# A change to a kernel

A Trainium2 kernel in raw Bass. Each change is traced through the code before it is run; then its result is given, and at the end why.

## The inputs

From the reference program:

~~~python
D_MODEL = 1024
BATCH = 1
SEQ = 256
DEPTH = 2
ROPE_THETA = 10000.0
NORM_EPS = 1e-6
QBLK = 128
NEG = -1e30
A_HEADS = 6
A_HEAD_DIM = 64
A_CONFIGS = ((128, 1), (512, 4), (2048, 16))
B_HEADS = 6
B_NOPE = 64
B_ROPE = 32
B_V = 64
B_Q_LORA = 384
B_KV_LORA = 128
C_HEADS = 4
C_QK = 32
C_V = 2 * C_QK
C_SUBLN_EPS = 1e-5
A_WIDTH = A_HEADS * A_HEAD_DIM
B_WIDTH = B_HEADS * B_V
C_WIDTH = C_HEADS * C_V
MIX_WIDTH = A_WIDTH + B_WIDTH + C_WIDTH
IN_SPLITS = (A_WIDTH, A_WIDTH, A_WIDTH,
             B_Q_LORA, B_KV_LORA, B_ROPE,
             C_HEADS * 2 * C_QK, C_HEADS * 2 * C_QK, C_WIDTH)
IN_COLS = int(sum(IN_SPLITS))
D_FF = 4 * D_MODEL
DEPTH_2 = 4
N_MIXERS = 3
N_RET = len(range(0, DEPTH_2, N_MIXERS))
N_CF = len(range(1, DEPTH_2, N_MIXERS))
N_SC = len(range(2, DEPTH_2, N_MIXERS))
RET_HEADS = 4
RET_DK = D_MODEL // RET_HEADS
RET_VDIM = 2 * D_MODEL
RET_DV = RET_VDIM // RET_HEADS
RET_CHUNK = 128
RET_IN = 2 * D_MODEL + 2 * RET_VDIM
ROPE_BASE = 10000.0
def setup_inputs(seed=0):
    out = dict(first_inputs(seed))
    for name, value in second_inputs(seed + 1).items():
        if name != "x":
            out[name + "_2"] = value
    return out
def setup_inputs(seed=0):
    import zlib
    import numpy as np
    out = dict(_drawn_inputs(seed))
    spreads = {}
    factors = {'mla_q_norm_g': 7.759,
     'mla_kv_norm_g': 3.167,
     'cf_b_pw1_2': 6.71,
     'cf_b_dw_2': 3.241,
     'cf_ln_b_2': 7.594,
     'cf_b_pw2_2': 4.181}
    for name, (base, spread) in spreads.items():
        noise = np.random.default_rng([zlib.crc32(name.encode()), seed]).standard_normal(out[name].shape)
        drawn = base * np.exp(spread * noise) if base else spread * noise
        out[name] = jnp.asarray(drawn.astype(out[name].dtype))
    for name, factor in factors.items():
        out[name] = (out[name] * factor).astype(out[name].dtype)
    return out
~~~

## The kernel

This version passes the check below. Parts that the changes do not touch are left out, as marked.

~~~python
from contextlib import ExitStack
import math
import concourse.bass as bass
from concourse import mybir
F32 = mybir.dt.float32
F32R = mybir.dt.float32r
I32 = mybir.dt.int32
ALU = mybir.AluOpType
ACT = mybir.ActivationFunctionType
AX = mybir.AxisListType
P = 128
D = 1024
S = 256
# ... lines 14 to 17 left out
AH, AD = 6, 64
BH, BN, BR, BV = 6, 64, 32, 64
BQ, BKV = 384, 128
CH, CQ, CV = 4, 32, 64
# ... lines 22 to 57 left out
C_MAPS = 2 * CH
B_END = C_MAPS + BH
MAPS = B_END + AH
B_ORDER, A_ORDER = (2, 3, 4, 5, 0, 1), (0, 1, 4, 5, 2, 3)
BLOCKS = 2 + BH + AH // 2
SETS = CH + BH + AH
STAGES, TURN_C = MAPS + 4, 15
# ... lines 65 to 85 left out
        self.sem = sem
        self.base = [sum(incs.get(k, 0) for k, _ in SECTIONS[:i]) for i in range(len(SECTIONS) + 1)]
    def at(self, sec, n):
        v = n + self.base[sec.index]
        return max(v, 0) if isinstance(v, int) else v
class Chain:
    def __init__(self, eng, sem):
        self.eng, self.sem, self.n = eng, sem, 0
# ... lines 94 to 100 left out
def build(nc, a, out):
    ctx = ExitStack()
    with ctx:
# ... lines 104 to 129 left out
        ps = ctx.enter_context(nc.psum_tensor("ps", [P, 8, 512], F32))
# ... lines 131 to 145 left out
        qb = region(o, NT, BH, BQD)
        kb = region(o + NT * BH * BQD, NT, BH, BQD)
        vb = region(o + 2 * NT * BH * BQD, NT, BH, BV)
        mixed = region(8000, NT, CH * CV)
        sm = region(8512, 4, 384)
        qkT = region(10048, 2, 512)
# ... lines 152 to 220 left out
        evac_v = Stage(sem("evac_v"), {"attn": 6})
# ... lines 222 to 242 left out
        kv_second = Stage(sem("kv_second"), {"attn": 1})
# ... lines 244 to 251 left out
        scores_ready = Stage(sem("scores_ready"), {"attn": MAPS})
        max_ready = Stage(sem("max_ready"), {"attn": MAPS})
        probs_ready = Stage(sem("probs_ready"), {"attn": MAPS})
        norm_done = Stage(sem("norm_done"), {"attn": MAPS})
# ... lines 256 to 258 left out
        pv_ready = Stage(sem("pv_ready"), {"attn": CH + (BH + AH) // 2})
        pv_sb = Stage(sem("pv_sb"), {"attn": CH})
# ... lines 261 to 305 left out
        halves_ready = sem("halves_ready")
        vec_step, pool_step, act_step = sem("vec_step"), sem("pool_step"), sem("act_step")
        stored = sem("stored")
        sections = [Section(i) for i in range(len(SECTIONS))]
        pairs = [(sections[i - 1] if i else None, sec) for i, sec in enumerate(sections)]
        def gain(name, index, c):
            r = ROWS[name] + index
            return gcol[:, c, r:r + 1]
        def xT_bank(sec, c, t):
            if sec.index == 0 and t == 1:
                return ps[:, 2 + c // 4, c % 4 * P:(c % 4 + 1) * P]
            return ps[:, 4 + c // 2, c % 2 * S + t * P:c % 2 * S + (t + 1) * P]
        def xT_at(sec, t, c):
            return 8 * (c // 4) + 4 * t + c % 4 + 1 if sec.index == 0 else 8 * t + c + 1
        def up_bank(k):
            return 6 - 2 * (k % 2)
        def norm_gain(sec, c):
            return first_g[:, c:c + 1] if sec.index == 0 else gain(*norm_of(sec), c)
        def before_cf(sec):
            return sec.index + 1 < len(sections) and sections[sec.index + 1].kind == "cf"
        def half_step(v, k):
            return v[:, k % 2, :, k // 2 * P:(k // 2 + 1) * P]
        def z_pair(j):
            return z_odd if j % 2 else z_even
        def conv_at(c, h=0):
            return c + 1 - (c > VEC_CHUNK) + 3 * h
        def two(v):
            return v.rearrange("p (a b) -> p a b", a=2)
        def map_at(s):
            return s if 0 <= s < MAPS else None
        def block_of(m):
            return m // 4 if m < C_MAPS else m - C_MAPS + 2 if m < B_END else 2 + BH + (m - B_END) // 2
        def first_of_block(m):
            return m % 4 == 0 if m < C_MAPS else m < B_END or (m - B_END) % 2 == 0
        def block_at(s):
            m = map_at(s)
            if m is not None and m >= C_MAPS and first_of_block(m):
                return m
            return {0: 0, 3: 4}.get(s)
        def last_of_block(b):
            return 4 * b + 3 if b < 2 else C_MAPS + b - 2 if b < 2 + BH else B_END + 2 * (b - 2 - BH) + 1
        def block_cols(b):
            if b < 2:
                return pr[:, :, QC0 + b * P:QC0 + (b + 1) * P], pr[:, :, KC0 + b * P:KC0 + (b + 1) * P], P
            if b < 2 + BH:
                h = B_ORDER[b - 2]
                return qb[:, :, h, :], kb[:, :, h, :], BQD
            h = A_ORDER[2 * (b - 2 - BH)]
            return pr[:, :, QA + h * AD:QA + (h + 2) * AD], pr[:, :, KA + h * AD:KA + (h + 2) * AD], P
        def rows_of(m):
            if m < C_MAPS:
                return slice(CQ * (m % 4), CQ * (m % 4 + 1))
            return slice(0, BQD) if m < B_END else slice(AD * ((m - B_END) % 2), AD * ((m - B_END) % 2 + 1))
        def scale_of(m):
            return (CQ if m < C_MAPS else BQD if m < B_END else AD) ** -0.5
# ... lines 361 to 369 stand in the diff
            return m // 2 if m < C_MAPS else m - CH
        def slot_of(m):
            return (m - 1) % 4 if m < C_MAPS and m % 2 == 1 else m % 4
        def value_of(e):
            if e < CH:
                return pr[:, :, VC0 + e * CV:VC0 + (e + 1) * CV]
            if e < CH + BH:
                return vb[:, :, B_ORDER[e - CH], :]
            h = A_ORDER[e - CH - BH]
            return pr[:, :, VA + h * AD:VA + (h + 1) * AD]
        def pv_of(e):
            return e if e < CH else CH + (e - CH) // 2
        def pair_out(i):
            if i < CH + 2:
                return u_h[:, 1, i - CH, :], u_l[:, 1, i - CH, :]
            if i < CH + 5:
                c = {CH + 2: 1, CH + 3: 2, CH + 4: 0}[i]
                return v_h[:, c, :], v_l[:, c, :]
            return u_h[:, 0, 1, :], u_l[:, 0, 1, :]
        def norm_of(sec):
            return (("ln1", sec.layer) if sec.kind == "attn" else ("ln2", sec.layer) if sec.kind in ("mlp1", "mlpf")
                    else ("norm", 4 * sec.layer + (2 if sec.kind == "mlp2" else 0)))
        def row_load(name, src, n=D):
            r = ROWS[name]
            return rows[r:r + src.shape[0], 0:n], src, rows_in
        gn = a["ret_gn_g_2"].rearrange("l (h n) -> (l h) n", n=D)
        row_loads = [row_load("ln1", a["ln1_g"]), row_load("ln2", a["ln2_g"]),
                     row_load("norm", a["norm_g_2"].rearrange("l r n -> (l r) n")), row_load("gn", gn),
                     row_load("bpw1", a["cf_b_pw1_2"].rearrange("l (h n) -> (l h) n", n=D)), row_load("wdw", a["cf_w_dw_2"][0]),
                     row_load("bdw", a["cf_b_dw_2"]), row_load("lng", a["cf_ln_g_2"]), row_load("lnb", a["cf_ln_b_2"]),
                     row_load("wconv", a["sc_w_conv_2"][0]), row_load("qn", a["mla_q_norm_g"], BQ),
                     row_load("kvn", a["mla_kv_norm_g"], BKV), row_load("subg", a["diff_subln_g"], CV),
                     (rows[ROWS["subg"]:ROWS["subg"] + DEPTH1, CV:2 * CV], a["diff_subln_g"], rows_in)]
        def tiles_of(sec):
            l = sec.layer
            if sec.kind in ("mlp1", "mlpf", "mlp2"):
                first = sec.kind != "mlp2"
                w_up = (a["w_up"] if first else a["mlp_w1_2"])[l].rearrange("(c p) n -> p c n", p=P)
                downs = list(down_tiles((a["w_down"] if first else a["mlp_w2_2"])[l], FF))
                for k in range(STEPS + 2):
                    if k < STEPS:
                        yield w_up[:, :, k * 256:(k + 1) * 256]
                    if 2 <= k < STEPS:
                        yield downs[k - 2]
                    elif k >= STEPS:
                        yield downs[k - 2]
            elif sec.kind == "attn":
                w = a["w_in"][l].rearrange("(h c p) n -> h p c n", h=2, p=P)
                for g in GROUPS[:3]:
                    for h in range(2):
                        yield w[h, :, :, 512 * g:min(512 * g + 512, IN_COLS)]
                yield a["mla_w_uq"][l].rearrange("(c p) n -> p c n", p=P)
                yield a["mla_w_ukv"][l].rearrange("(c p) n -> p c n", p=P)
                for g in GROUPS[3:]:
# ... lines 424 to 427 left out
            elif sec.kind == "ret":
# ... lines 429 to 440 left out
            elif sec.kind == "cf":
# ... lines 442 to 446 left out
            elif sec.kind == "sc":
# ... lines 448 to 522 left out
        def _(pe):
# ... lines 524 to 535 left out
            def keep_busy(bank, n):
                for _ in range(n):
                    pe.matmul(ps[:, bank, 0:S], ident[:], masks[:, 0, 0:S], start=True, stop=True)
            def feed_x(prev, sec, t):
                if t == 1 and sec.index > 0:
                    pe.wait_ge(xT_lo.sem, xT_lo.at(sec, KC))
                for h in range(2):
                    if prev is not None:
# ... lines 544 to 557 left out
            def wide_part(sec, c, t, kc, n, wsl, bank, off, start, stop):
                slot = sec.slot(c)
                pe.wait_ge(xT_lo.sem, xT_lo.at(sec, xT_at(sec, t, kc)))
                return three(ps[:, bank, off:off + n], xT_h[:, kc, t * P:(t + 1) * P], xT_l[:, kc, t * P:(t + 1) * P],
                             w_hi[:, slot, wsl], w_lo[:, slot, wsl], start, stop)
            def very_first_group(sec):
# ... lines 564 to 586 left out
                for h, t in ((0, 1), (1, 0), (1, 1)):
                    for kl in range(4):
                        if (h, t, kl) == (0, 1, 0):
                            turn_first(sec, 0, 1)
                        elif (h, t, kl) == (0, 1, 2):
# ... lines 592 to 660 left out
            def up(sec, bank, c, between=None):
                slot = tile_ready(sec, c)
                for f in range(2):
                    if f == 1 and between:
                        between()
                    for kc in range(KC):
                        wsl = slice(kc * 256 + f * P, kc * 256 + (f + 1) * P)
                        ins = three(ps[:, bank, f * S:(f + 1) * S], w_hi[:, slot, wsl], w_lo[:, slot, wsl],
                                    xT_h[:, kc, :], xT_l[:, kc, :], kc == 0, kc == KC - 1)
                ins.then_inc(used[slot], 1)
            def up_halves(sec, k, c, between=None):
                slot = high_ready(sec, c)
                for f in range(2):
                    if f == 1 and between:
                        between()
                    bank = up_bank(k) + f
                    def high(kc):
                        wsl = slice(kc * 256 + f * P, kc * 256 + (f + 1) * P)
                        return pe.matmul(ps[:, bank, :], w_hi[:, slot, wsl], xT[:, kc, :, :].rearrange("p a b -> p (a b)"),
# ... lines 680 to 684 left out
                    for kc in range(KC):
                        wsl = slice(kc * 256 + f * P, kc * 256 + (f + 1) * P)
                        pe.matmul(ps[:, bank, 0:S], w_lo[:, slot, wsl], xT_h[:, kc, :], start=False, stop=False)
# ... lines 688 to 705 left out
            def last_downs(sec, k, c, then, late=False):
                if sec.kind == "ret":
                    parts = [(i, t, h) for t in range(NT) for i, h in (((0, 0), (0, 1), (1, 0), (1, 1)) if t == 0 else ((0, 0), (1, 0), (0, 1), (1, 1)))]
                elif late:
# ... lines 710 to 712 left out
                for i, t, h in parts:
# ... lines 714 to 725 left out
                    elif i == 1:
# ... lines 727 to 742 left out
                        pe.wait_ge(sum_done.sem, sum_done.at(sec, k - 3))
                    up_halves(sec, k, 2 * k - 2)
                    down(sec, k - 2, 2 * k - 1)
                last_downs(sec, STEPS - 2, 30, then)
            def attn(prev, sec, then):
                first_group(prev, sec)
                def turn_rows():
                    pe.wait_ge(rows_in, 16 * len(row_loads))
                    for c in range(KC):
                        n = ROWS_AT[c]
                        ins = pe.transpose(ps[:, 6 + c // 4, (c % 4) * P:(c % 4) * P + n], rows[0:n, c * P:(c + 1) * P], ident[0:n, 0:n])
                    ins.then_inc(rowsT, 1)
                def latents():
                    pe.wait_ge(evac_a.sem, evac_a.at(sec, 2))
                    pe.wait_ge(evac_v.sem, evac_v.at(sec, 2))
                    for b in range(2):
                        for j in range(2):
                            for t in range(NT):
                                c0 = CQ0 + (2 * b + j) * P
                                ins = pe.transpose(ps[:, 4 + b, j * S + t * P:j * S + (t + 1) * P],
                                                   pr[:, t, c0:c0 + P], ident[:])
                        ins.then_inc(lat_T.sem, 1)
                for p in range(1, 3):
                    if p == 2:
                        pe.wait_ge(evac_a.sem, evac_a.at(sec, 1))
                        pe.wait_ge(evac_v.sem, evac_v.at(sec, 1))
                    n = min(512, IN_COLS - 512 * GROUPS[p])
                    wide(sec, 2 * p, n, 0, 2 * (p % 2))
                    if sec.index == 0 and p == 1:
                        turn_rows()
                    if p == 2:
                        latents()
                    wide(sec, 2 * p + 1, n, 1, 2 * (p % 2))
                pe.wait_ge(lat_lo.sem, lat_lo.at(sec, 4))
                slot = tile_ready(sec, UQ)
                n, half = BH * BQD, BH * BQD // 2
                for t in range(NT):
                    for h in range(2):
                        for c in range(BQ // P):
                            wsl = slice(c * n + h * half, c * n + (h + 1) * half)
                            tok = slice(t * P, (t + 1) * P)
                            ins = three(ps[:, (2, 6)[t] + h, 0:half], u_h[:, c // 2, c % 2, tok], u_l[:, c // 2, c % 2, tok],
                                        w_hi[:, slot, wsl], w_lo[:, slot, wsl], c == 0, c == BQ // P - 1)
                    if t == 0:
                        ins.then_inc(uq_ready.sem, 1)
                    else:
                        ins.then_inc(used[slot], 1)
                def turn_block(m):
                    b = block_of(m)
                    q, k, d = block_cols(b)
                    if b == 0:
                        pe.wait_ge(rope_c.sem, rope_c.at(sec, 1))
                    if b == 2:
                        pe.wait_ge(rope_b.sem, rope_b.at(sec, 1))
                        pe.wait_ge(kv_first.sem, kv_first.at(sec, 1))
                        pe.wait_ge(kv_second.sem, kv_second.at(sec, 1))
                    if b == 2 + BH:
                        pe.wait_ge(rope_a.sem, rope_a.at(sec, 1))
                    if b == 3 + BH:
                        pe.wait_ge(rope_a_late.sem, rope_a_late.at(sec, 1))
                        pe.wait_ge(feed_lo.sem, feed_lo.at(sec, C_FED))
                    pe.wait_ge(qkT_sb.sem, qkT_sb.at(sec, b))
                    for j, v in enumerate((q, k)):
                        for t in range(NT):
                            ins = pe.transpose(ps[0:d, 4, j * S + t * P:j * S + (t + 1) * P], v[:, t, :], ident[:])
                    ins.then_inc(qkT_ready.sem, 1)
# ... lines 809 to 830 stand in the diff
                def turn_probs(m):
                    e = set_of(m)
                    pe.wait_ge(norm_done.sem, norm_done.at(sec, m + 1))
                    if e > 0:
                        pT_copied(e - 1)
                    else:
                        pe.wait_ge(kv_second.sem, kv_second.at(sec, 1))
                    for j in range(3):
                        ins = pe.transpose(ps[:, 6, j * P:(j + 1) * P], sm[:, slot_of(m), j * P:(j + 1) * P], ident[:])
                    ins.then_inc(pT_ready.sem, 1)
                def values_c(e):
                    pT_copied(e)
                    pe.wait_ge(pv_sb.sem, pv_sb.at(sec, e))
                    v = value_of(e)
                    pe.matmul(ps[:, 7, 0:64], pT[:, e % 3, 0:P], v[:, 0, :], start=True, stop=True)
                    pe.matmul(ps[:, 7, 64:128], pT[:, e % 3, P:2 * P], v[:, 0, :], start=True, stop=False)
                    pe.matmul(ps[:, 7, 64:128], pT[:, e % 3, 2 * P:3 * P], v[:, 1, :], start=False, stop=True).then_inc(pv_ready.sem, 1)
                def values_pair(e):
                    i = pv_of(e)
                    pT_copied(e - 1)
                    pT_copied(e)
                    if i == CH:
                        pe.wait_ge(pv_sb.sem, pv_sb.at(sec, CH))
                    else:
                        pe.wait_ge(feed_lo.sem, feed_lo.at(sec, FED[i - 1]))
                    for k in range(2):
                        for o in range(2):
                            v = value_of(e - 1 + o)
                            cols = slice(k * P, S)
                            ins = pe.matmul(ps[64 * o:64 * o + 64, 7, cols], v[:, k, :], pT[:, (e - 1 + o) % 3, 2 * k * P:2 * P + k * P],
                                            start=k == 0, stop=k == 1)
                    ins.then_inc(pv_ready.sem, 1)
                def latent_values():
                    slot = tile_ready(sec, UKV)
                    half = BH * (BN + BV) // 2
                    for t in range(NT):
                        if t == 0:
                            pe.wait_ge(evac_a.sem, evac_a.at(sec, 3))
                            pe.wait_ge(evac_v.sem, evac_v.at(sec, 3))
                        else:
                            pe.wait_ge(q_half.sem, q_half.at(sec, 2))
                        for h in range(2):
                            wsl = slice(h * half, (h + 1) * half)
                            tok = slice(t * P, (t + 1) * P)
                            ins = three(ps[:, (0, 6)[t] + h, 0:half], u_h[:, 1, 1, tok], u_l[:, 1, 1, tok],
                                        w_hi[:, slot, wsl], w_lo[:, slot, wsl], True, True)
                        if t == 0:
                            ins.then_inc(ukv_ready.sem, 1)
                        else:
                            ins.then_inc(used[slot], 1)
                def wide_chunk(c, h, bank0, kl):
                    slot = tile_ready(sec, c)
                    for t in range(NT):
                        ins = wide_part(sec, c, t, 4 * h + kl, 512, slice(kl * 512, (kl + 1) * 512), bank0 + t, 0,
                                        h == 0 and kl == 0, h == 1 and kl == 3)
                    if kl == 3:
                        ins.then_inc(used[slot], 1)
                def late_chunk(i):
                    for kc in (2 * (i % 4), 2 * (i % 4) + 1):
                        c, first = LATE_TILE + kc // 4, kc % 4 * 512 + 256 * (i // 4)
                        slot = tile_ready(sec, c)
                        for t in range(NT):
                            ins = wide_part(sec, c, t, kc, 256, slice(first, first + 256), 2 * (i // 4) + t, 0, kc == 0, kc == KC - 1)
                        if i >= 4 and kc % 4 == 3:
                            ins.then_inc(used[slot], 1)
                        elif i == 3 and kc == KC - 1:
                            ins.then_inc(late_k.sem, 1)
                def out_chunk(k, i):
                    slot = tile_ready(sec, OUT_TILE + k)
                    t, cc = i // 2, i % 2
                    if k == 0 and cc == 0:
                        n = 5 + t
                        pe.wait_ge(evac_a.sem, evac_a.at(sec, n))
                        pe.wait_ge(evac_v.sem, evac_v.at(sec, n))
                    for h in range(2):
                        ins = out_part(slot, u_h[:, k, cc, :], u_l[:, k, cc, :], cc, t, h, k == 0 and cc == 0, False)
                    if i == 3:
                        ins.then_inc(used[slot], 1)
                def turn_c():
                    pe.wait_ge(sub_done.sem, sub_done.at(sec, 1))
                    pe.wait_ge(qkT_sb.sem, qkT_sb.at(sec, 3 + BH))
                    for j in range(2):
                        for t in range(NT):
                            ins = pe.transpose(ps[:, 4, j * S + t * P:j * S + (t + 1) * P], mixed[:, t, j * P:(j + 1) * P], ident[:])
                    ins.then_inc(feed_T.sem, 1)
                def filler(s):
                    if s < 8:
                        if s == 0:
                            pe.wait_ge(q_half.sem, q_half.at(sec, 1))
                        wide_chunk(MID_TILE + s // 4, s // 4, 2, s % 4)
# ... lines 921 to 926 stand in the diff
                        late_chunk(s - 8)
                    elif s < 24:
                        pe.wait_ge(feed_lo.sem, feed_lo.at(sec, C_FED if s < 20 else B23_B45_FED))
                        out_chunk((s - 16) // 4, s % 4)
                latent_values()
                for s in range(STAGES):
                    if block_at(s) is not None:
                        turn_block(block_at(s))
# ... lines 935 to 951 stand in the diff
                        if e < CH:
                            values_c(e)
                        elif e % 2:
                            values_pair(e)
                    filler(s)
                slots = [tile_ready(sec, OUT_TILE + 2), tile_ready(sec, OUT_TILE + 3)]
                def late_out(k, cc, t, h, stop=False):
                    i, c = ((0, 1), (2, None))[k][cc], cc
                    lh, ll = (u_h[:, 0, 1, :], u_l[:, 0, 1, :]) if i is None else (v_h[:, i, :], v_l[:, i, :])
                    return out_part(slots[k], lh, ll, c, t, h, False, stop)
                pe.wait_ge(feed_lo.sem, feed_lo.at(sec, A45_FED))
                for h in range(2):
                    late_out(0, 0, 0, h)
                    late_out(0, 1, 0, h)
                    late_out(1, 0, 0, h)
                pe.wait_ge(feed_lo.sem, feed_lo.at(sec, A23_FED))
                for h in range(2):
                    late_out(1, 1, 0, h, True).then_inc(acc_ready.sem, 1)
                for h in range(2):
                    late_out(0, 0, 1, h)
                    ins = late_out(0, 1, 1, h)
                    if h == 1:
                        ins.then_inc(used[slots[0]], 1)
                        then(False)
                    late_out(1, 0, 1, h)
                    ins = late_out(1, 1, 1, h, True)
                    if h == 0:
                        ins.then_inc(acc_ready.sem, 1)
                    else:
                        ins.then_inc(used[slots[1]], 1)
                then(True)
            def ret(prev, sec, then):
                def half_group(c, h, bank0):
                    wide(sec, c, 512, h, bank0)
                def pv(h):
                    pe.wait_ge(value_lo.sem, value_lo.at(sec, h + 1))
                    pe.wait_ge(decayed_lo.sem, decayed_lo.at(sec, h + 1))
                    if h >= 2:
                        pe.wait_ge(y_normed.sem, y_normed.at(sec, h - 1))
                    b, i = 4 + 2 * (h % 2), h % 2
                    three(ps[:, b, :], rS_h[:, i, 0:P], rS_l[:, i, 0:P], rv_h[:, 0, :], rv_l[:, 0, :], True, True)
                    three(ps[:, b + 1, :], rS_h[:, i, P:S], rS_l[:, i, P:S], rv_h[:, 0, :], rv_l[:, 0, :], True, False)
                    three(ps[:, b + 1, :], rS_h[:, i, S:S + P], rS_l[:, i, S:S + P], rv_h[:, 1, :], rv_l[:, 1, :], False,
                          True).then_inc(ret_pv.sem, 1)
                def scores(h):
                    pe.wait_ge(rope_done.sem, rope_done.at(sec, 2 * h + 2))
                    for kt in range(2):
                        for c in range(2):
                            cq, ck = 2 * h + c, 8 + 2 * h + c
                            dst = ps[:, h, 0:S] if kt == 0 else ps[:, h, S:S + P]
                            ins = pe.matmul(dst, rqkT[:, ck, kt * P:(kt + 1) * P], rqkT[:, cq, kt * P:S], start=c == 0, stop=c == 1)
                    ins.then_inc(ret_scores.sem, 1)
                first_group(prev, sec)
                half_group(2, 0, 2)
# ... lines 1006 to 1015 left out
                for n in range(2 * RH):
# ... lines 1017 to 1019 left out
                    if n in (3, 5, 7):
                        if n == 3:
                            pe.wait_ge(evac_a.sem, evac_a.at(sec, 3))
                        scores((n - 3) // 2)
                pe.wait_ge(ret_decayed.sem, ret_decayed.at(sec, 2))
                half_group(14, 0, 0)
                scores(3)
# ... lines 1027 to 1040 left out
                def turn_y(k, bank):
                    pe.wait_ge(y_gated.sem, y_gated.at(sec, k // 2 + 1))
                    for c in range(2):
                        for t in range(NT):
                            ins = pe.transpose(ps[:, bank, c * S + t * P:c * S + (t + 1) * P],
# ... lines 1046 to 1067 left out
            def cf(prev, sec, then):
# ... lines 1069 to 1071 left out
                def conv(c, tok=slice(0, S)):
                    bank = c % 4
# ... lines 1074 to 1077 left out
                    elif c >= 4 and c - 4 != VEC_CHUNK:
# ... lines 1079 to 1085 left out
                    for r in reversed(range(TAP_SETS)):
                        first = max(tok.start, 4 * (TAP_SETS - 2 - r))
                        for g in range(4):
                            ins = pe.matmul(ps[32 * g:32 * g + 32, bank, first:tok.stop], tap_w[:, g, c, r, :],
# ... lines 1090 to 1129 left out
                def out_half(t, k):
# ... lines 1131 to 1144 left out
                    elif k < 3:
# ... lines 1146 to 1205 left out
        def _(act):
# ... lines 1207 to 1232 left out
            def sum_added(prev, t):
                if prev.kind in POST.split():
                    for h in range(2):
# ... lines 1236 to 1240 left out
                        elif b < 3:
# ... lines 1242 to 1251 left out
            def sum_x(prev, sec, t):
                if prev is not None:
# ... lines 1254 to 1285 left out
            def begin(prev, sec):
                if prev is None:
                    opening(sec)
                    return
                for t in range(NT):
                    if not (prev.kind == "cf" and t == 0):
                        sum_added(prev, t)
                    if sec is None:
# ... lines 1294 to 1298 left out
                if sec is None:
# ... lines 1300 to 1306 left out
                elif sec.kind in ("cf", "sc"):
# ... lines 1308 to 1352 left out
            def attn(prev, sec):
# ... lines 1354 to 1365 left out
                act.wait_ge(evac_v.sem, evac_v.at(sec, 2))
# ... lines 1367 to 1376 left out
                if sec.index == 0:
                    evac(sec, 2, IN_COLS - 2048)
                    act.activation(pr[:, 1, 2048:IN_COLS], ps[:, 1, 0:IN_COLS - 2048], ACT.Copy, scale=rstd[:, 1:2]).then_inc(evac_v.sem, 1)
# ... lines 1380 to 1384 left out
                for t in range(NT):
# ... lines 1386 to 1389 left out
                    for h in range(2):
                        n = BH * BQD // 2
# ... lines 1392 to 1405 left out
                ins.then_inc(kv_second.sem, 1)
                def block_out(m):
# ... lines 1408 to 1412 left out
                    act.activation(qkT[0:d, b % 2, :], ps[0:d, 4, :], ACT.Copy).then_inc(qkT_sb.sem, 1)
                for s in range(STAGES):
                    if block_at(s) is not None:
# ... lines 1416 to 1420 left out
                    m = map_at(s - 3)
# ... lines 1422 to 1427 left out
                    m = map_at(s - 1)
                    if m is not None:
                        act.wait_ge(max_ready.sem, max_ready.at(sec, m + 1))
                        for t in range(NT):
                            c = slice(0, P) if t == 0 else slice(P, P + S)
                            j = 2 * (m % 4) + t
                            ins = act.activation(sm[:, m % 4, c], sm[:, m % 4, c], ACT.Exp, bias=negmax[:, j:j + 1], scale=-1.0,
                                                 accum_out=zsum[:, j:j + 1])
                        ins.then_inc(probs_ready.sem, 1)
                    m = map_at(s - 4)
                    if m is not None and m >= C_MAPS and m % 2:
# ... lines 1439 to 1458 left out
                    elif s in (14, 15):
                        prepare_half(sec, 11, s - 14)
                    elif s % 4 in (1, 2) and s not in (13,):
# ... lines 1462 to 1541 left out
            def cf(prev, sec):
# ... lines 1543 to 1596 left out
                def high(t, k):
# ... lines 1598 to 1609 left out
                    elif t == 1:
# ... lines 1611 to 1687 left out
        def _(pool):
# ... lines 1689 to 1692 left out
            def begin(prev, sec):
                for t in range(NT):
                    if prev is not None and prev.kind in POST.split():
                        pool.wait_ge(post_sum.sem, post_sum.at(prev, t + 1))
                        pool.tensor_tensor(prs[:, t:t + 1], pms[:, t:t + 1], mhalf[:, 0:1], ALU.pow).then_inc(post_rs.sem, 1)
                    if prev is not None and prev.kind == "mlpf":
                        pool.wait_ge(fin_ss.sem, fin_ss.at(prev, t + 1))
                        rsqrt(frs[:, t:t + 1], fms[:, t:t + 1], fss[:, t:t + 1], 1, 1.0 / D, EPS).then_inc(fin_rs.sem, 1)
                if sec is not None and sec.kind not in MLP.split():
# ... lines 1702 to 1722 left out
            def attn(sec):
# ... lines 1724 to 1728 left out
                for t in range(NT):
                    ins = rotate(pool, step, qb[:, t, :, BN:BQD], BH, BR // 2, rope[:, t, 64:80], rope[:, t, 80:96],
                                 rope_pa[:, 0:BH * BR], rope_pb[:, 0:BH * BR])
# ... lines 1732 to 1752 left out
        def _(vec):
# ... lines 1754 to 1808 left out
            def finish(prev, t, ins, sec=None):
# ... lines 1810 to 1813 left out
                if prev.kind in POST.split():
# ... lines 1815 to 1817 left out
                    if sec is not None:
                        feed_x(sec, 0, 5, 7)
                    vec.wait_ge(post_rs.sem, post_rs.at(prev, t + 1))
                    for h in range(2):
                        c = slice(h * 512, (h + 1) * 512)
                        stt(x[:, t, c], part[:, c], prs[:, t:t + 1], x[:, t, c], ALU.mult, ALU.add).then_inc(x_half.sem, 1)
                        if sec is not None and h == 0:
# ... lines 1825 to 1858 left out
            def begin(prev, sec):
                if prev is None:
# ... lines 1861 to 1869 left out
                elif prev.kind == "mlpf":
# ... lines 1871 to 1877 left out
                else:
                    for t in range(NT):
                        add(prev, t)
                        if sec is not None:
                            feed_x(sec, t)
                if sec is not None:
# ... lines 1884 to 1967 left out
            def attn(prev, sec):
                c64, s64 = [rope[:, t, 0:32] for t in range(NT)], [rope[:, t, 32:64] for t in range(NT)]
                c32, s32 = [rope[:, t, 64:80] for t in range(NT)], [rope[:, t, 80:96] for t in range(NT)]
                def evac(p, n=512):
# ... lines 1972 to 1974 left out
                    ts(pr[:, 1, c:c + n], ps[:, 2 * (p % 2) + 1, 0:n], rstd[:, 1:2], None, ALU.mult).then_inc(evac_v.sem, 1)
                def queries(t):
                    vec.wait_ge(evac_v.sem, evac_v.at(sec, 2))
# ... lines 1978 to 1982 left out
                def keys():
                    vec.wait_ge(evac_a.sem, evac_a.at(sec, 3))
                    vec.wait_ge(evac_v.sem, evac_v.at(sec, 3))
# ... lines 1986 to 1992 left out
                def shared_key():
                    for t in range(NT):
                        vec.tensor_copy(kb[:, t, :, BN:BQD], pr[:, t, KR0:KR0 + BR].unsqueeze(1).to_broadcast([P, BH, BR]))
# ... lines 1996 to 1998 left out
                        stt(u_l[:, c // 2, c % 2, :], ps[:, 4 + c // 2, (c % 2) * S:(c % 2 + 1) * S],
                            gain("qn" if c < 3 else "kvn", sec.layer, c % 3), u_h[:, c // 2, c % 2, :].bitcast(F32),
                            ALU.mult, ALU.subtract).then_inc(lat_lo.sem, 1)
                begin(prev, sec)
                if sec.index > 0:
                    prepare(sec, 0)
                vec.wait_ge(rstd_ready.sem, rstd_ready.at(sec, 2))
                evac(0)
                if sec.index == 0:
                    columns()
                prepare(sec, 1)
                if sec.index == 0:
                    evac(1)
                    prepare(sec, 2)
                    queries(1)
                    prepare(sec, 3)
                    queries(0)
                    latent_lows()
                    prepare(sec, 4)
                    keys()
                else:
                    prepare(sec, 2)
                    prepare(sec, 3)
                    evac(1)
                    for t in range(NT):
                        queries(t)
                    shared_key()
                    latent_lows()
                    prepare(sec, 4)
                    evac(2, IN_COLS - 2048)
                    keys()
                prepare(sec, 5)
                if sec.index == 0:
                    shared_key()
                    lambdas()
                vec.wait_ge(masks_in, 16)
                def normalise(m):
                    j, second = 2 * (m % 4), m < C_MAPS and m % 2 == 1
                    vec.wait_ge(probs_ready.sem, probs_ready.at(sec, m + 1))
                    step.link(vec.reciprocal(rz[:, j:j + 2], zsum[:, j:j + 2]))
                    if second:
                        step.link(ts(rz[:, j:j + 2], rz[:, j:j + 2], neglam[:, sec.layer:sec.layer + 1], None, ALU.mult))
                        vec.wait_ge(norm_done.sem, norm_done.at(sec, m))
                    for t in range(NT):
                        c = slice(0, P) if t == 0 else slice(P, P + S)
                        if second:
                            first = sm[:, slot_of(m), c]
                            ins = stt(first, sm[:, m % 4, c], rz[:, j + t:j + t + 1], first, ALU.mult, ALU.add)
                        else:
                            ins = ts(sm[:, m % 4, c], sm[:, m % 4, c], rz[:, j + t:j + t + 1], None, ALU.mult)
                    ins.then_inc(norm_done.sem, 1)
                def maxima(m):
                    vec.wait_ge(scores_ready.sem, scores_ready.at(sec, m + 1))
                    if m >= 4:
                        vec.wait_ge(pT_ready.sem, pT_ready.at(sec, set_of(m - 4) + 1))
# ... lines 2054 to 2060 stand in the diff
                    i = pv_of(set_of(m))
                    hi, lo = pair_out(i)
                    vec.wait_ge(feed_hi.sem, feed_hi.at(sec, FED[i]))
                    tt(lo, ps[:, 7, 0:S], hi.bitcast(F32), ALU.subtract).then_inc(feed_lo.sem, 1)
                for s in range(STAGES):
                    if s == 2 and sec.index == 0:
                        finish_setup()
                    m = map_at(s - 5)
                    if m is not None and m >= C_MAPS and m % 2:
                        pair_low(m)
                    if s == 13:
                        vec.wait_ge(sub_sq.sem, sub_sq.at(sec, 1))
                        vec.tensor_reduce(sss, tmp[:, 0:512].rearrange("p (h d) -> p h d", d=CV), AX.X, ALU.add).then_inc(sub_ss.sem, 1)
                    m = map_at(s - 2)
                    if m is not None and m < C_MAPS:
                        normalise(m)
                    if s == TURN_C:
                        vec.wait_ge(feed_hi.sem, feed_hi.at(sec, C_FED))
                        stt(u_l[:, 0, :, :].rearrange("p a b -> p (a b)"), ps[:, 4, :], gain("subg", sec.layer, 0),
                            u_h[:, 0, :, :].rearrange("p a b -> p (a b)").bitcast(F32), ALU.mult, ALU.subtract).then_inc(feed_lo.sem, 1)
                    m = map_at(s - 1)
                    if m is not None:
                        maxima(m)
                    m = map_at(s - 2)
                    if m is not None and m >= C_MAPS:
                        normalise(m)
                    m = map_at(s - 4)
                    if m is not None and m < C_MAPS and m % 2:
                        e = set_of(m)
                        vec.wait_ge(pv_ready.sem, pv_ready.at(sec, e + 1))
                        vec.tensor_copy(mixed[:, :, e * CV:(e + 1) * CV],
                                        ps[:, 7, 0:128].rearrange("p (t d) -> p t d", t=NT)).then_inc(pv_sb.sem, 1)
                    if s == 13:
                        vec.wait_ge(sub_rs.sem, sub_rs.at(sec, 1))
                        for t in range(NT):
                            v = mixed[:, t, :].rearrange("p (h d) -> p h d", d=CV)
                            ins = tt(v, v, srs[:, 4 * t:4 * t + 4].unsqueeze(2).to_broadcast([P, CH, CV]), ALU.mult)
                        ins.then_inc(sub_done.sem, 1)
                    if s == 8:
                        evac(3)
                    if s == 11:
                        vec.wait_ge(late_k.sem, late_k.at(sec, 1))
                        ts(pr[:, 1, 512:VA], ps[:, 1, 0:256], rstd[:, 1:2], None, ALU.mult).then_inc(evac_v.sem, 1)
                    if s == 15:
                        vec.wait_ge(used[sec.slot(LATE_TILE + 1)], sec.fill(LATE_TILE + 1) + 1)
                        ts(pr[:, 1, VA:1024], ps[:, 3, 0:256], rstd[:, 1:2], None, ALU.mult).then_inc(evac_v.sem, 1)
                    if s in (9, 10):
                        t = s - 9
                        vec.wait_ge(evac_a.sem, evac_a.at(sec, 4))
                        vec.wait_ge(evac_v.sem, evac_v.at(sec, 4))
                        ins = rotate(vec, step, pr[:, t, 0:512].rearrange("p (h d) -> p h d", d=AD), 512 // AD, AD // 2,
                                     c64[t], s64[t], rope_va, rope_vb)
                        if t == 0:
                            step.link(ins)
                        else:
                            ins.then_inc(rope_a.sem, 1)
                            vec.wait_ge(rope_a.sem, rope_a.at(sec, 1))
                    if s == 14:
                        vec.wait_ge(evac_a.sem, evac_a.at(sec, 5))
                        vec.wait_ge(evac_v.sem, evac_v.at(sec, 5))
                        for t in range(NT):
                            ins = rotate(vec, step, pr[:, t, 512:VA].rearrange("p (h d) -> p h d", d=AD), (VA - 512) // AD, AD // 2,
                                         c64[t], s64[t], rope_va[:, 0:VA - 512], rope_vb[:, 0:VA - 512])
                            if t == 0:
                                step.link(ins)
                            else:
                                ins.then_inc(rope_a_late.sem, 1)
                    if s <= 5:
                        prepare_half(sec, 6 + s // 2, s % 2)
                    elif s in (16, 17):
                        prepare_half(sec, 11, s - 16)
                    elif s % 4 in (3, 0) and s != 15:
                        prepare_half(sec, 8 + (s - 2) // 4, (s + 1) % 4)
                pair_low(MAPS - 1)
                prepare_half(sec, 13, 1)
                prepare(sec, 14)
            def ret(prev, sec):
                def value_low(h):
                    for t in range(NT):
                        vec.wait_ge(value_hi.sem, value_hi.at(sec, 2 * h + t + 1))
# ... lines 2141 to 2415 left out
~~~

## The check

Each version is built for the chip and then run in the instruction-level simulator with its race detector on. The run must end, and the outputs must be finite and agree with the reference within bounds. A version can fail by a data race, a semaphore race, a deadlock, NaN or inf, wrong values, a read of memory that it has not written, or a refusal by the build. The simulator fills memory that was never written with NaN and refuses most reads of bytes that still belong to an earlier tile.

## Change 1, to the kernel above

~~~diff
--- before.py
+++ after.py
@@ -361,9 +361,12 @@
         def mask_of(m):
             return masks[:, 1 if m < B_END else 0, :]
         def side_by_side(m):
-            return m < C_MAPS - 2
-        def score_bank(m):
-            return (5, 0, 1)[m % 3] if side_by_side(m) else 5
+            return m < C_MAPS
+        def score_out(m, t):
+            if m == C_MAPS - 1 or m >= B_END and (m - B_END) % 2:
+                return ps[:, 6, 3 * P:4 * P] if t == 0 else ps[:, 7, S:2 * S]
+            bank = (5, 0, 1)[m % 3] if m < C_MAPS - 2 else 5
+            return ps[:, bank, 0:P] if t == 0 else ps[:, bank, P:P + S]
         def ends_set(m):
             return m is not None and (m >= C_MAPS or m % 2 == 1)
         def set_of(m):
@@ -809,22 +812,24 @@
                 def scores(m):
                     b, r = block_of(m), rows_of(m)
                     pe.wait_ge(qkT_sb.sem, qkT_sb.at(sec, b + 1))
-                    pe.wait_ge(max_ready.sem, max_ready.at(sec, 4 if m == C_MAPS - 2 else m))
-                    pe.matmul(ps[:, 5, 0:P], qkT[r, b % 2, 0:P], qkT[r, b % 2, S:S + P], start=True, stop=True)
-                    pe.matmul(ps[:, 5, P:P + S], qkT[r, b % 2, P:S], qkT[r, b % 2, S:2 * S], start=True,
+                    pe.wait_ge(max_ready.sem, max_ready.at(sec, m))
+                    pe.matmul(score_out(m, 0), qkT[r, b % 2, 0:P], qkT[r, b % 2, S:S + P], start=True, stop=True)
+                    pe.matmul(score_out(m, 1), qkT[r, b % 2, P:S], qkT[r, b % 2, S:2 * S], start=True,
                               stop=True).then_inc(scores_ready.sem, 1)
                 def scores_pair(m):
                     b = block_of(m)
                     pe.wait_ge(qkT_sb.sem, qkT_sb.at(sec, b + 1))
-                    pe.wait_ge(max_ready.sem, max_ready.at(sec, m - 1))
+                    pe.wait_ge(max_ready.sem, max_ready.at(sec, m if m >= B_END else 4 if m == C_MAPS - 2 else m - 1))
                     if m == 0:
                         pe.wait_ge(kv_first.sem, kv_first.at(sec, 1))
+                    if m == C_MAPS - 2:
+                        pe.wait_ge(kv_second.sem, kv_second.at(sec, 1))
                     for i in (m, m + 1):
                         r = rows_of(i)
-                        pe.matmul(ps[:, score_bank(i), 0:P], qkT[r, b % 2, 0:P], qkT[r, b % 2, S:S + P], start=True, stop=True)
+                        pe.matmul(score_out(i, 0), qkT[r, b % 2, 0:P], qkT[r, b % 2, S:S + P], start=True, stop=True)
                     for i in (m, m + 1):
                         r = rows_of(i)
-                        pe.matmul(ps[:, score_bank(i), P:P + S], qkT[r, b % 2, P:S], qkT[r, b % 2, S:2 * S], start=True,
+                        pe.matmul(score_out(i, 1), qkT[r, b % 2, P:S], qkT[r, b % 2, S:2 * S], start=True,
                                   stop=True).then_inc(scores_ready.sem, 1)
                 def pT_copied(e):
                     pe.wait_ge(pT_sb.sem, pT_sb.at(sec, e + 1))
@@ -921,6 +926,7 @@
                     elif s < 16:
                         if s == 8:
                             pe.wait_ge(kv_first.sem, kv_first.at(sec, 1))
+                            pe.wait_ge(max_ready.sem, max_ready.at(sec, C_MAPS - 2))
                         if s == 12:
                             pe.wait_ge(evac_a.sem, evac_a.at(sec, 4))
                             pe.wait_ge(evac_v.sem, evac_v.at(sec, 4))
@@ -935,17 +941,16 @@
                     if s == TURN_C:
                         turn_c()
                     new = map_at(s - 1)
-                    late = new is not None and new >= B_END
+                    if new is not None and new >= B_END and new % 2 == 0:
+                        scores_pair(new)
                     if new is not None and side_by_side(new):
                         if new % 2 == 0:
                             scores_pair(new)
-                    elif new is not None and not late:
+                    elif new is not None and new < B_END:
                         scores(new)
                     m = map_at(s - 3)
                     if ends_set(m):
                         turn_probs(m)
-                    if late:
-                        scores(new)
                     m = map_at(s - 4)
                     if ends_set(m):
                         e = set_of(m)
@@ -2054,7 +2059,7 @@
                     for t in range(NT):
                         c = slice(0, P) if t == 0 else slice(P, P + S)
                         j = 2 * (m % 4) + t
-                        ins = vec.tensor_tensor_reduce(sm[:, m % 4, c], ps[:, score_bank(m), c], mask_of(m)[:, c], -scale_of(m), 3.0e38,
+                        ins = vec.tensor_tensor_reduce(sm[:, m % 4, c], score_out(m, t), mask_of(m)[:, c], -scale_of(m), 3.0e38,
                                                        ALU.add, ALU.min, negmax[:, j:j + 1])
                     ins.then_inc(max_ready.sem, 1)
                 def pair_low(m):
~~~

### Trace

1. The hunks in order.
 - `side_by_side` now covers m < 8, where it covered m < 6. `score_bank` becomes `score_out(m, t)`. For m = 7, 15, 17, 19 it gives bank 6 columns 384:512 (t = 0) and bank 7 columns 256:512 (t = 1). Other maps use bank 5, 0 or 1 for m < 6, and bank 5 afterwards.
 - `scores`: waits for `max_ready` m, output by `score_out`.
 - `scores_pair`: waits for m if m >= 14, 4 if m = 6, else m - 1, and adds a `kv_second` wait at m = 6.
 - `filler` at s = 8 gains a wait for `max_ready` 6.
 - Stage loop: maps 14..19 are issued in pairs at s = 15, 17, 19, before `turn_probs`. The late single `scores` is gone.
 - `maxima` reads `score_out(m, t)`.

2. Constants: C_MAPS = 8, B_END = 14, MAPS = 20, STAGES = 24. Shapes: t = 0 is 128 columns and t = 1 is 256 columns, so 384:512 and 256:512 fit, each inside one bank. `score_out(m, 0)` and the mask slice 0:128 have equal width, as do the t = 1 forms. VectorE takes one PSUM input per instruction, the mask being in SBUF. The operands are legal.

3. Early pairs. m = 0: banks 5, 0. m = 2: banks 1, 5, with `max_ready` 1, so map 0 has left bank 5. m = 4: banks 0, 1, with `max_ready` 3, so maps 1 and 2 are out. m = 6: bank 5 last held map 3, and `max_ready` 4 covers it. These rotate correctly.

4. Do the late chunks overwrite maps 4 and 5 in banks 0 and 1? `late_chunk(0)` at s = 8 writes banks 0 and 1. The added `max_ready.at(sec, C_MAPS - 2)` means maxima(0..5) are done. Closed by that line.

5. Does any new wait form a cycle? PE at s = 15 needs `max_ready` 14, which is maxima(13) at vector stage 14. That needs scores 13 (PE s = 14) and `pT_ready` 6 (`set_of(9)` = 5, turned at PE s = 12). Both are earlier. At s = 17, maxima(15) is at vector stage 16 and needs scores 15 (PE s = 15) and `pT_ready` 8 (turned at PE s = 14). At s = 8, maxima(5) is at vector stage 6. No cycle appears.

6. Does `start=True` in bank 7 break an accumulation? `values_c` and `values_pair` issue their start and continue matmuls contiguously, with no score between them. TensorE matmuls stay in program order. Bits cleared by a score matmul belong to no open group; the groups that `filler` holds open are in banks 0 to 3, and the scores issued meanwhile are in other banks. Closed.

7. Bank 7 for m >= 14. At s = 15 `scores_pair(14)` writes 256:512. The last user of 0:256 is `values_pair(5)` at s = 13, read by `pair_low(9)` at vector stage 14, ahead of maxima(13) in the same stage. `pair_low` also waits for `feed_hi`. Thus `max_ready` 14 covers both readers. For m = 16, `pair_low(11)` precedes maxima(15). For m = 18, `pair_low(13)` precedes maxima(17). Ordered.

8. Bank 7 for m = 7. PE at s = 5 runs `values_c(0)` into `ps[:, 7, 0:64]` and `64:128`. The vector engine copies `ps[:, 7, 0:128]` at vector stage 5, after normalise(3) and maxima(4) of that stage. PE at s = 7 writes `ps[:, 7, 256:512]` in `scores_pair(6)`. Which wait between them covers the copy?
 - `max_ready` 4 is maxima(3), vector stage 4: too early.
 - `turn_probs(3)` at s = 6 waits for `norm_done` 4: normalise(3) precedes the copy.
 - `pT_copied(0)` concerns the copy of probabilities, not this one.
 - The `pv_sb` 1 wait is in `values_c(1)`, after the scores in stage 7.
 - `kv_second` was met before `turn_probs(1)`.
 - `filler(6)` needs tile 9's preparation, whose lines are partly left out. The printed vector calls prepare later tiles by then, and no preparation of tile 9 visibly follows the copy.
 So a TensorE write and a VectorE read of one bank, on all four quadrants, have no order. Columns differ, but the Trainium skill (PSUM page) says that such a pair collides even on disjoint columns and must be guarded by bank × quadrant.

9. Bank 6 on the reader side. `maxima(7)` at vector stage 8 reads `ps[:, 6, 384:512]` once `scores_ready` reaches 8. PE at s = 8 runs `turn_probs(5)`, writing `ps[:, 6, 0:384]`. Its waits are `norm_done` 6 (normalise(5), vector stage 7) and `pT_copied(1)`. Neither follows maxima(7), and maxima(7) waits only for `pT_ready` 2 (`set_of(3)` = 1), turned at s = 6. Nothing orders the pair in either direction. The same shape recurs for map 15: maxima(15) at vector stage 16 against `turn_probs(13)` at PE s = 16, which waits for `norm_done` 14 (stage 15) and `pT_copied(8)`.

10. Bank 6 on the writer side. `turn_probs(3)` at s = 6 fills 0:384, and its copy raises `pT_sb` to 2. `scores_pair(6)` at s = 7 writes 384:512 with no `pT_sb` wait; `pT_copied(1)` comes later, in `values_c(1)`. Similarly `turn_probs(11)` at s = 14 is followed by `scores_pair(14)` at s = 15 with only `qkT_sb` and `max_ready` 14. The copying lines are left out, but their completion is not awaited before either pair. In the earlier form bank 6 held only the transposes in this loop, with `pT_copied(e - 1)` before each refill.

11. Does the kernel elsewhere treat a bank as one unit? `feed_x` waits for `xT_lo.at(sec, KC)` before t = 1, although `xT_bank` puts t = 1 in other columns of the same banks. For section 0 it moves t = 1 to banks 2 and 3. Both fit a bank-level rule. The rule itself rests on the PSUM page.

12. Remaining places. The first use of bank 6/7 scores after the `latent_values` data is closed by the `kv_second` wait at m = 6. `scores(8)` at s = 9 waits for `max_ready` 8, so bank 5 is free of map 6. The data bytes are disjoint throughout, so values would be right if timing spared the banks. After the last pair, `pair_low(19)` follows maxima(19), and the final `late_out` waits need `feed_lo`, so the next section's use of banks 6 and 7 is behind the last score read.

13. Weighing. Deadlock, shapes and accumulation close. The standing fault is bank sharing: bank 7 for map 7 against the vector copy of set 0 (step 8), then bank 6 against the probability copies and `turn_probs` (steps 9 and 10). The earliest met is in the first attention section at PE stage 7. The bytes do not overlap, so a detector that looks only at bytes would let it pass; that is the residual chance. The forecast is a PSUM bank conflict reported as a data race.

Verdict before the run: it fails with a data race (chance of passing: 27 in 100).

### Result

The version failed with a data race.

~~~text
PsumBankConflict: PSUM bank conflict (core 0): PE WRITE(ps) and the earlier DVE READ(ps) both use PSUM bank 7, partitions 0-31, and nothing orders them: the earlier instruction is DVE instruction #118 and engine PE is only synchronized with DVE instructions through #113.
Prior Instruction I-15495 : DVE TensorCopy wait:S[pv_ready]>=1 out=[dt.float32@arena_set+8000:[[16384, 128], [256, 2], [1, 64]]] in=[dt.float32@ps_set+3584:[[4096, 128], [1, 128]]]  update:S[pv_sb]++1
Current Instruction I-1181 :  PE Matmult out=[dt.float32@ps_set+3840:[[4096, 128], [1, 256]]] in=[dt.float32@arena_set+1583680:[[16384, 32], [1, 256]], dt.float32@arena_set+1583552:[[16384, 32], [1, 128]]] start_tensor_calc=True stop_tensor_calc=True tile_size=(32, 128) tile_position=(96, 0)  update:S[scores_ready]++1
~~~

## Trying a fix

Step 8 found this fault: the PE write is `score_out(7, 1)` in bank 7, and DVE #118 is set 0's copy, past #113. A repair needs `pv_sb` 1 before that pair, plus bank 6 ordering both ways for steps 9 and 10, at all four pairs sent there.

~~~diff
--- before.py
+++ after.py
@@ -823,5 +823,8 @@
                     if m == 0:
                         pe.wait_ge(kv_first.sem, kv_first.at(sec, 1))
+                    if m >= C_MAPS - 2:
+                        pT_copied(set_of(m - 3))
                     if m == C_MAPS - 2:
+                        pe.wait_ge(pv_sb.sem, pv_sb.at(sec, 1))
                         pe.wait_ge(kv_second.sem, kv_second.at(sec, 1))
                     for i in (m, m + 1):
@@ -835,4 +838,6 @@
                     pe.wait_ge(pT_sb.sem, pT_sb.at(sec, e + 1))
                 def turn_probs(m):
+                    if m + 2 < MAPS and (m == C_MAPS - 3 or m >= B_END - 1 and m % 2):
+                        pe.wait_ge(max_ready.sem, max_ready.at(sec, m + 3))
                     e = set_of(m)
                     pe.wait_ge(norm_done.sem, norm_done.at(sec, m + 1))
@@ -2057,4 +2062,6 @@
                     if m >= 4:
                         vec.wait_ge(pT_ready.sem, pT_ready.at(sec, set_of(m - 4) + 1))
+                    if m > B_END and m % 2:
+                        vec.wait_ge(pT_sb.sem, pT_sb.at(sec, set_of(m - 3) + 1))
                     for t in range(NT):
                         c = slice(0, P) if t == 0 else slice(P, P + S)
~~~

The copy of set 0 now precedes map 7's write. Probability copies precede each pair, and maxima 7, 15, 17, 19 precede `turn_probs` 5, 13, 15, 17. Maxima 15, 17, 19 also await the copy of the set turned after their pair. The main new risk is a cycle: `turn_probs(13)` needs maxima 15, fed by PE stage 15 and likely by ACT stage 15, so none appears. Left-out ACT lines keep some doubt. Chance of passing: 84 in 100.

The patched version passed the check.

The run confirms that the three hunks together satisfy the check; none was tested alone, and the patched version was not run on a chip. The patch cures the fault and keeps the pairs. It gives up the overlap of `turn_probs` 5, 13, 15 and 17 with maxima 7, 15, 17 and 19. The `pT_sb` wait added to `maxima` is likely covered already by `pair_low`'s `feed_hi`, but that rests on left-out ACT lines. The bank 6 ordering also takes it that `pT_sb` is raised once the copy has read bank 6, and those lines are left out too.

## Why change 1 failed

The deciding rule comes from the message and the PSUM page: two engines must be ordered per bank and quadrant, even on disjoint columns.

Before the change map 7 was scored in bank 5. The printed lines put only value products in bank 7 in this loop, ordered by `pv_sb` and later by `feed_lo`.

On silicon the PSUM page measured such overlaps as status 1004, with reads returning wrong data.

The trace in hindsight. Step 8 decided it: it named the bank, the map, the copy and the missing wait. Its remark on tile 9 can be closed from print: `filler(4)` already needed that tile, while the copy needs `pv_ready` 1 from PE stage 5.

The result settles the doubt in step 13: the detector does not look only at bytes, since it reports a conflict over a bank on disjoint columns.

The bank 6 conflicts of steps 9 and 10 were never reported. For step 9, and for the map 14 pair of step 10, the run stopped first; they are likely real. Step 9's shape also recurs for maps 17 and 19. Map 7's write to bank 6 is different: it is issued before the reported write. Whether the probability copy had yet to run, or a left-out line orders the two, the print does not show. The patched version orders all these places, so its pass does not show which of them would have failed.

To carry over. When matmul outputs move into unused columns of a PSUM bank that another engine also uses, check that a wait issued before the new write covers each earlier read or write by another engine in the same bank and quadrants, whatever its columns. Here `pv_sb` came only later in the same stage. Check the reverse too: a later read or write by another engine in the same bank and quadrants has to be ordered after the new write, and likewise after the new read.
